# A change to a kernel

A Trainium2 kernel in raw Bass. Each change is traced through the code before it is run; then its result is given, and at the end why.

## The inputs

From the reference program:

~~~python
D_MODEL = 2048
BATCH = 1
SEQ = 256
DEPTH = 2
DEC_BATCH = 8
DEC_SEQ = 8
PAST_LEN = 2048
PAGE_SIZE = 128
HEAD_DIM = 64
A_DIM = D_MODEL // 4
B_DIM = D_MODEL // 4
C_DIM = D_MODEL // 2
A_HEADS = A_DIM // HEAD_DIM
B_HEADS = B_DIM // HEAD_DIM
C_Q_HEADS = C_DIM // HEAD_DIM
C_KV_HEADS = 2
C_GROUP = C_Q_HEADS // C_KV_HEADS
MIX_DIM = A_DIM + B_DIM + C_DIM
C_KV_DIM = C_KV_HEADS * HEAD_DIM
A_BRANCHES = ((128, 1), (512, 4), (2048, 16))
A_MAX_WINDOW = 2048
C_WINDOW = 128
BLOCK = 128
ROPE_THETA = 500000.0
ROPE_DIM = HEAD_DIM // 4
B_DECAY_LORA = 96
B_AAA_LORA = 96
B_GATE_LORA = 64
B_COLS = 3 * B_DIM + B_DECAY_LORA + B_AAA_LORA + B_GATE_LORA
IN_COLS = 3 * A_DIM + B_COLS + C_DIM + 2 * C_KV_DIM
IN_SPLITS = (A_DIM, 2 * A_DIM, 3 * A_DIM, 3 * A_DIM + B_COLS, 3 * A_DIM + B_COLS + C_DIM, 3 * A_DIM + B_COLS + C_DIM + C_KV_DIM)
B_SPLITS = (B_DIM, 2 * B_DIM, 3 * B_DIM, 3 * B_DIM + B_DECAY_LORA, 3 * B_DIM + B_DECAY_LORA + B_AAA_LORA)
~~~

The reference program's inputs, by name, type and shape:

~~~text
x_prompt: float32 [1, 256, 2048]
x_sample: float32 [8, 8, 2048]
cache_a_k: float32 [2, 8, 2048, 8, 64]
cache_a_v: float32 [2, 8, 2048, 8, 64]
cache_c_k: float32 [2, 8, 128, 2, 64]
cache_c_v: float32 [2, 8, 128, 2, 64]
state_b_wkv: float32 [2, 8, 8, 64, 64]
state_b_shift: float32 [2, 8, 1792]
g_mix: float32 [2, 2048]
w_in: float32 [2, 2048, 4608]
w_out: float32 [2, 2048, 2048]
b_mu: float32 [2, 1792]
b_w0: float32 [2, 512]
b_w2: float32 [2, 96, 512]
b_a0: float32 [2, 512]
b_a2: float32 [2, 96, 512]
b_g2: float32 [2, 64, 512]
b_k_k: float32 [2, 512]
b_k_a: float32 [2, 512]
b_r_k: float32 [2, 512]
b_lnx_w: float32 [2, 512]
b_lnx_b: float32 [2, 512]
c_sink: float32 [2, 2, 8]
g_ffn: float32 [2, 2048]
w_gate: float32 [2, 2048, 5632]
w_up: float32 [2, 2048, 5632]
w_down: float32 [2, 5632, 2048]
g_final: float32 [2048]
~~~

## The kernel

This version passes the check below. Parts that the changes do not touch are left out, as marked.

~~~python
import math
from contextlib import ExitStack
import numpy as np
import concourse.bass as bass
from concourse import mybir
ALU = mybir.AluOpType
ACT = mybir.ActivationFunctionType
AX_X = mybir.AxisListType.X
F32 = mybir.dt.float32
F32R = mybir.dt.float32r
P = 128
D = 2048
DEPTH = 2
SEQ = 256
NB = 8
TS = 8
NS = NB * TS
TOK = SEQ + NS
KT = D // P
HD = 64
DFF = 5632
FC = 11
NCH = DFF // P // FC
# ... lines 24 to 27 left out
NEG = -1.0e30
DECAY = -math.exp(-0.5)
QA, KA, VA, BR, QC, KC, VC = 0, 4, 8, 12, 26, 34, 35
# ... lines 31 to 36 stand in the diff
        a = np.asarray(a, np.float64).reshape(a.shape[0], -1)
        full = np.zeros((P, a.shape[1]))
        full[:a.shape[0]] = a
# ... lines 40 to 89 left out
    for size in LEVELS:
        put(f"lev{size}", pair(size))
    for name, size in (("P", 64), ("S", TS)):
# ... lines 93 to 99 left out
    def __call__(self, sem, by=1):
        self.n[id(sem)] = self.n.get(id(sem), 0) + by
        return self.n[id(sem)]
def segments():
    out, n = [], 0
# ... lines 105 to 111 stand in the diff
    return out
def build(nc, I, O, at):
    ctx = ExitStack()
    with ctx:
# ... lines 116 to 120 left out
        def place(name, shape, offset, dt=F32):
            return nc.alloc_sbuf_tensor_at(name, shape, dt, offset=offset)
        ncon = max(o + n for o, n in at.values())
        RX, RC, RP, RH, RW = region(20480), region(ncon * 4), region(46080), region(40960), region(49152)
        RS, RM = region(31744), region(1440)
        xT = place("xT", [P, KT, TOK], RX)
        con = place("con", [P, ncon], RC)
        par = place("par", [P, N_PAR], RM)
# ... lines 129 to 132 left out
        pT = place("pT", [P, NP_TILES, TOK], RP)
        hh = place("hh", [P, KT, TOK], RH, F32R)
        hl = place("hl", [P, KT, TOK], RH + 20480, F32R)
        sq = place("sq", [P, KT, TOK], RH + 20480)
# ... lines 137 to 144 stand in the diff
        ht = [place(f"ht{i}", [P, 4, TOK], RP + 32000 + 5120 * i) for i in range(2)]
        ssum = place("ssum", [P, TOK], RP + 42240)
        rsb = place("rsb", [P, TOK], RP + 43520)
        prow = place("prow", [N_PAR, P], RP)
        srow = place("srow", [NB * 14, P], RP + 512)
# ... lines 150 to 158 left out
        S0T = place("S0T", [P, NB, 4, P], RH + 17920)
        RKm = place("RKm", [P, 1024], RH + 34304)
        dA, dB, dK, dR, gg, e1, e2, yy = (place(n, [P, 4, TOK], RW + 5120 * i) for i, n in enumerate(
            ("dA", "dB", "dK", "dR", "gg", "e1", "e2", "yy")))
        vt, at_, bt, kt_ = (place(n, [P, 512], RW + 25600 + 2048 * i) for i, n in enumerate(("vt", "at_", "bt", "kt_")))
# ... lines 164 to 177 stand in the diff
        shr = place("shr", [126, P], RW + 35840)
        cK = [place(f"cK{i}", [P, 10, 512], RH if i == 0 else RW) for i in range(2)]
# ... lines 180 to 201 left out
        ssk = [place(f"ssk{i}", [P, 2], RS + 30016 + 64 * i) for i in range(2)]
        snk = place("snk", [P, 1], RS + 30144)
        PS = ctx.enter_context(nc.psum_tensor("PS", [P, 8, 512], F32))
        def C(name, rows=P, cols=None):
# ... lines 206 to 215 stand in the diff
        sem = {n: ctx.enter_context(nc.semaphore("s_" + n)) for n in names}
        segs = segments()
        block = ctx.enter_context(nc.Block())
        landed, count = {}, 0
        for (l, kind, c, n0, blocks, kts, nd) in segs:
            landed[n0] = count
            count += 16 * nd * (blocks // 2)
        def start_of(l, kind, c=0):
            return next(x[3] for x in segs if x[:3] == (l, kind, c))
        def seg(l, kind, c=0):
            return next(x for x in segs if x[:3] == (l, kind, c))
# ... lines 227 to 230 left out
        def _(sp):
            want = Tally()
            outs = Tally()
            def load(j, l, kind, c, b):
                r = raw[j]
                inc = sem[f"w{j}"]
                if kind in ("in", "inkv"):
                    w = I["w_in"][l].rearrange("(k p) n -> p k n", p=P)
                    c0 = 0 if kind == "in" else KC * P
                    sp.dma_start(r[:], w[:, :, bass.ds(b * P + c0, P)]).then_inc(inc, 16)
                elif kind == "inq":
                    w = I["w_in"][l].rearrange("(k p) n -> p k n", p=P)
                    for half in range(2):
                        sp.dma_start(r[:, :, half * HD:(half + 1) * HD],
                                     w[:, :, bass.ds(b * HD + (QC * P + half * 512), HD)]).then_inc(inc, 16)
                elif kind == "out":
                    w = I["w_out"][l]
                    sp.dma_start(r[:, 0:8], w[0:1024].rearrange("(k p) n -> p k n", p=P)[:, :, bass.ds(b * P, P)]).then_inc(inc, 16)
                    for half in range(2):
                        rows = w[1024 + 512 * half:1536 + 512 * half].rearrange("(k p) n -> p k n", p=HD)
                        sp.dma_start(r[half * HD:(half + 1) * HD, 8:16], rows[:, :, bass.ds(b * P, P)]).then_inc(inc, 16)
                elif kind == "down":
                    w = I["w_down"][l][c * FC * P:(c + 1) * FC * P].rearrange("(k p) n -> p k n", p=P)
                    sp.dma_start(r[:, 0:FC], w[:, :, bass.ds(b * P, P)]).then_inc(inc, 16)
            def load_gu(j, l, c, i):
                w = I["w_gate" if j == 0 else "w_up"][l].rearrange("(k p) n -> p k n", p=P)
                sp.dma_start(raw[j][:], w[:, :, bass.ds(i * P + c * FC * P, P)]).then_inc(sem[f"w{j}"], 16)
            def stream(l, kind, c=0):
                _, _, _, n0, blocks, kts, nd = seg(l, kind, c)
                def pair(i, first):
                    for j in range(2):
                        if not (first and n0 == 0):
                            sp.wait_ge(sem["wl"], 2 * i + (n0 + j - 1))
                        load_gu(j, l, c, i) if kind == "gu" else load(j, l, kind, c, 2 * i + j)
                pair(0, True)
# ... lines 266 to 275 stand in the diff
                for name, r0, n in (("g_mix", G_MIX, 16), ("g_ffn", G_FFN, 16), ("b_mu", MU, 14), ("b_w0", W0, 4),
                                    ("b_a0", A0, 4), ("b_k_k", KK, 4), ("b_k_a", KA_, 4), ("b_r_k", RK_, 4),
                                    ("b_lnx_w", LNW, 4), ("b_lnx_b", LNB, 4)):
                    sp.dma_start(prow[r0:r0 + n, :], I[name][l].rearrange("(r c) -> r c", c=P)).then_inc(sem["par"], 16)
                sp.dma_start(prow[G_FIN:G_FIN + 16, :], I["g_final"].rearrange("(r c) -> r c", c=P)).then_inc(sem["par"], 16)
                sp.dma_start(srow[:], I["state_b_shift"][l].rearrange("b (r c) -> (b r) c", c=P)).then_inc(sem["par"], 16)
                sp.dma_start(sink[:], I["c_sink"][l].rearrange("k g -> (k g)").rearrange("(o n) -> o n", o=1).broadcast_to([P, 16])).then_inc(sem["par"], 16)
                sp.wait_ge(sem["zero"], 2 * l + 1)
                sp.dma_start(lora[0][0:LORA_W, :], I["b_w2"][l]).then_inc(sem["lora"], 16)
                sp.dma_start(lora[1][96:128, :], I["b_a2"][l][0:32]).then_inc(sem["lora"], 16)
                sp.dma_start(lora[2][0:64, :], I["b_a2"][l][32:96]).then_inc(sem["lora"], 16)
                sp.dma_start(lora[3][64:128, :], I["b_g2"][l]).then_inc(sem["lora"], 16)
                for b in range(NB):
                    for h2 in range(2):
                        sp.dma_start(S0in[h2 * HD:(h2 + 1) * HD, b, :, h2 * HD:(h2 + 1) * HD],
                                     I["state_b_wkv"][l, b].rearrange("(f h) i j -> h i f j", h=2)[h2]).then_inc(sem["s0"], 16)
# ... lines 292 to 297 left out
                sp.wait_ge(sem["Soc"], 9 * l + 9)
                for h2 in range(2):
                    for b in range(NB):
                        sp.dma_start(O["new_wkv_sample"][l, b].rearrange("(f h) i j -> h i f j", h=2)[h2],
                                     Sout[h2 * HD:(h2 + 1) * HD, b]).then_inc(sem["souts"], 16)
                    sp.dma_start(O["new_wkv_prompt"][l, 0].rearrange("(f h) i j -> h i f j", h=2)[h2],
                                 SoutP[h2 * HD:(h2 + 1) * HD]).then_inc(sem["souts"], 16)
                def cache(b, which):
# ... lines 306 to 312 left out
                    sp.dma_start(small[b % 2][:], I["cache_c_" + which.lower()][l, b].rearrange("r h d -> r (h d)")).then_inc(s, 16)
# ... lines 314 to 318 left out
                sp.dma_start(snk[:], I["c_sink"][l].rearrange("k g -> (k g)").unsqueeze(1).unsqueeze(2).broadcast_to([16, TS, 1])).then_inc(sem["snk"], 16)
# ... lines 320 to 328 left out
                def next_keys(b):
                    sp.wait_ge(sem["sc"], 13 * (NB * l + b - 1))
# ... lines 331 to 339 left out
                    next_keys(b)
                for b in (4, 5, 6, 7):
# ... lines 342 to 352 stand in the diff
                    sp.dma_start(O["y_prompt"][0, q * P:(q + 1) * P, :], yout[q][:]).then_inc(sem["fin"], 16)
                else:
                    sp.dma_start(O["y_sample"].rearrange("b t d -> (b t) d"), yout[2][0:NS, :]).then_inc(sem["fin"], 16)
# ... lines 356 to 359 left out
        def _(pool):
            for l in range(DEPTH):
                if l:
                    pool.wait_ge(sem["ev"], layer_first[l])
                for i in range(4):
                    pool.memset(lora[i][:], 0.0)
                pool.memset(S0in[:], 0.0).then_inc(sem["zero"], 1)
                pool.wait_ge(sem["xm"], l + 1)
                pool.memset(S0P[:], 0.0)
# ... lines 369 to 374 stand in the diff
                    z = pool.memset(qdC[i][:], 0.0)
                z.then_inc(sem["qz"], 1)
                pool.wait_ge(sem["qz"], l + 1)
                pool.wait_ge(sem["rope"], l + 1)
                for q in range(NB // 2):
# ... lines 380 to 382 left out
                    for h2 in range(2):
                        rows = slice(h2 * HD, h2 * HD + HD)
                        for f in range(4):
                            c0 = (2 * f + h2) * TS
# ... lines 387 to 391 left out
        def _(act):
            want = Tally()
            def take(name, by=1):
                act.wait_ge(sem[name], want(sem[name], by))
            def split(n0, i, j, kts, nd):
                act.wait_ge(sem[f"w{j}"], 16 * nd * i + (landed[n0] + 16 * nd))
                if not (n0 == 0 and isinstance(i, int) and i == 0):
                    act.wait_ge(sem["mm"], 2 * i + (n0 + j - 1))
                act.activation(wh[j][:, 0:kts], raw[j][:, 0:kts], ACT.Copy).then_inc(sem["wh"], 1)
            def stream(l, kind, c=0, ready=False, ahead=None):
                _, _, _, n0, blocks, kts, nd = seg(l, kind, c)
                if not ready:
                    split(n0, 0, 0, kts, nd)
                def pair(i, last):
                    split(n0, i, 1, kts, nd)
                    if kind == "gu":
                        act.wait_ge(sem["mm"], 2 * i + (n0 + 1))
                        act.activation(ge[:], PS[:, 0, 0:TOK], ACT.Exp, scale=-1.0).then_inc(sem["gexp"], 1)
                    if not last:
                        split(n0, i + 1, 0, kts, nd)
                    elif ahead:
                        _, _, _, m0, _, k2, d2 = seg(*ahead)
                        split(m0, 0, 0, k2, d2)
                if blocks > 2:
                    with act.Fori(0, blocks // 2 - 1) as i:
                        pair(i, False)
                pair(blocks // 2 - 1, True)
# ... lines 419 to 427 left out
                    act.activation(hh[:, 4 * g:4 * g + 4], ht[g % 2][:], ACT.Copy).then_inc(sem["hh"], 1)
            for q in range(12):
                take("xtr")
                nt = P if q < 8 else NS
                tau, k0 = q // 4, q % 4 * 4
# ... lines 433 to 435 left out
            for l in range(DEPTH):
                if l:
                    act.wait_ge(sem["ev"], layer_first[l])
# ... lines 439 to 455 left out
                act.activation(gg[:], PS[:, 0:4, 0:TOK], ACT.Copy).then_inc(sem["gc"], 1)
# ... lines 457 to 461 left out
                for r in range(8):
                    take("st")
                    act.activation(S0T[:, r], PS[:, 4 + r % 4, :].rearrange("p (f i) -> p f i", f=4), ACT.Copy).then_inc(sem["stc"], 1)
                for tau in range(3):
                    nt = P if tau < 2 else NS
                    for q, dst in enumerate((vt, at_, bt, kt_)):
# ... lines 468 to 479 stand in the diff
                        rows, cols = slice(h2 * HD, h2 * HD + HD), slice(h2 * HD, h2 * HD + HD)
                        src = PS[rows, 4 + r % 4, :].rearrange("p (f j) -> p f j", f=4)[:, :, cols]
                        dst = Sout[rows, r] if r < 8 else SoutP[rows]
                        a = act.activation(dst, src, ACT.Copy)
                    a.then_inc(sem["Soc"], 1)
                root(e1)
                act.wait_ge(sem["souts"], 16 * 18 * (l + 1))
                for q in range(9):
# ... lines 488 to 490 left out
                    act.activation(tk[q % 3][0:nt, q // 3, :], PS[0:nt, q % 6, 0:n], ACT.Copy).then_inc(sem["kvc"], 1)
                for u in range(24 + 3):
                    if u < 24:
                        take("nmx")
                        for q in range(2):
                            cols = slice(0, P) if q == 0 else slice(P, 384)
# ... lines 497 to 502 left out
                    if 2 <= u < 26:
# ... lines 504 to 507 left out
                        act.activation(ppt[v % 2][:], PS[:, 2 + v % 2, 0:384], ACT.Copy).then_inc(sem["ptc"], 1)
# ... lines 509 to 515 left out
                def key_tiles(q):
                    for b in (2 * q, 2 * q + 1):
                        for m in range(13):
                            n = QUADS[m // 4][1] * P if m < 12 else P
                            take("ktp")
                            if NB * l + b or m >= 3:
                                act.wait_ge(sem["sc"], 13 * (NB * l + b) + m - 2)
                            act.activation(ktr[m % 3 if m < 12 else 0][:, 0:n], PS[:, 4 + (13 * b + m) % 2, 0:n], ACT.Copy).then_inc(sem["ktc"], 1)
# ... lines 524 to 533 left out
                for q in range(NB // 2):
# ... lines 535 to 538 left out
                    for r in range(4):
# ... lines 540 to 546 left out
                        else:
                            bank = PS[:, 7, :].rearrange("p (b k c) -> p b k c", b=2, k=2)
                            act.activation(ptC[:, :, 0], bank[:, :, 0], ACT.Copy)
                            a = act.activation(ptC[0:NS, :, 1], bank[0:NS, :, 1], ACT.Copy)
# ... lines 551 to 567 stand in the diff
        @block.vector
        def _(dve):
            want = Tally()
            def take(name, by=1):
                dve.wait_ge(sem[name], want(sem[name], by))
            def done(ins, name="dve"):
                ins.then_inc(sem[name], 1)
                dve.wait_ge(sem[name], want(sem[name]))
            tt, ts, stt = dve.tensor_tensor, dve.tensor_scalar, dve.scalar_tensor_tensor
            def split(n, j, kts):
                dve.wait_ge(sem["wh"], n + 1)
                tt(wl[j][:, 0:kts], raw[j][:, 0:kts], wh[j][:, 0:kts].bitcast(F32), ALU.subtract).then_inc(sem["wl"], 1)
            def stream(l, kind, c=0, ready=False, ahead=None):
                _, _, _, n0, blocks, kts, nd = seg(l, kind, c)
                tile0 = {"in": 0, "inq": QC, "inkv": KC}.get(kind, 0)
                if not ready:
                    split(n0, 0, kts)
                def drain(i, j):
                    if kind in ("in", "inq", "inkv"):
                        dve.wait_ge(sem["mm"], 2 * i + (n0 + j + 1))
                        dve.tensor_copy(pT[:, bass.ds(2 * i + (tile0 + j), 1), :].rearrange("p o t -> p (o t)"), PS[:, j, 0:TOK]).then_inc(sem["ev"], 1)
                    elif kind in ("out", "down"):
                        dve.wait_ge(sem["mm"], 2 * i + (n0 + j + 1))
                        x = xT[:, bass.ds(2 * i + j, 1), :].rearrange("p o t -> p (o t)")
                        tt(x, x, PS[:, j, 0:TOK], ALU.add).then_inc(sem["ev"], 1)
                    elif j == 0:
                        pairs = (l * NCH + c) * FC
                        dve.wait_ge(sem["gexp"], i + (pairs + 1))
                        ts(gt[:], ge[:], 1.0, None, ALU.add).then_inc(sem["act"], 1)
                        dve.wait_ge(sem["act"], 5 * (i + pairs) + 1)
                        dve.reciprocal(gt[:], gt[:]).then_inc(sem["act"], 1)
                        dve.wait_ge(sem["act"], 5 * (i + pairs) + 2)
                        tt(gt[:], gt[:], PS[:, 0, 0:TOK], ALU.mult).then_inc(sem["ev"], 1)
                    else:
# ... lines 602 to 609 stand in the diff
                        dve.wait_ge(sem["ev"], 2 * i + (n0 + 2))
                        tt(lo, ga[:], hi.bitcast(F32), ALU.subtract).then_inc(sem["act"], 2)
                def pair(i, last):
                    split(2 * i + (n0 + 1), 1, kts)
                    drain(i, 0)
                    if not last:
                        split(2 * i + (n0 + 2), 0, kts)
                    elif ahead:
                        _, _, _, m0, _, k2, _ = seg(*ahead)
                        split(m0, 0, k2)
                    drain(i, 1)
                if blocks > 2:
                    with dve.Fori(0, blocks // 2 - 1) as i:
                        pair(i, False)
                pair(blocks // 2 - 1, True)
                dve.wait_ge(sem["ev"], n0 + blocks)
            def rms():
# ... lines 627 to 629 left out
                done(ts(rsb[:], PS[:, 2, 0:TOK], 1.0 / D, 1e-6, ALU.mult, ALU.add), "vr")
                take("sd")
# ... lines 632 to 643 stand in the diff
                return x[0:nt, 0:8 * nt].rearrange("p (b h t) -> p b h t", b=2, h=4)
            def mask(name, nt):
                return C(name, nt, nt).unsqueeze(1).unsqueeze(1).broadcast_to([nt, 2, 4, nt])
            def halves():
                return [slice(0, HD), slice(HD, P)]
            def rwkv(l):
# ... lines 650 to 717 left out
                for tau in range(3):
                    c0, nt = tau * P, P if tau < 2 else NS
                    kind = "P" if tau < 2 else "S"
# ... lines 721 to 725 left out
                    done(dve.tensor_copy(heads(MT, nt), banks(4, nt)), "Gc")
# ... lines 727 to 730 left out
                    done(tt(heads(TT, nt), heads(TT, nt), mask("ident", nt), ALU.add))
                    take("G")
                    tt(heads(NTm, nt), banks(0, nt), mask("strict" + kind, nt), ALU.mult)
                    take("G")
# ... lines 735 to 753 stand in the diff
                            done(tt(S0P[:], S0P[:], ps, ALU.add))
                            ch = 2 * tau + c
                            done(tt(S0P[:], S0P[:], pc[:, :, ch:ch + 1].broadcast_to([P, 4, P]), ALU.mult))
                            done(tt(S0P[:], S0P[:], C("headones").unsqueeze(1).broadcast_to([P, 4, P]), ALU.mult), "SP")
                    take("Y")
                    if tau == 0:
# ... lines 760 to 773 stand in the diff
                        s0 = S0T[rows, :, f, h2 * HD:h2 * HD + HD]
# ... lines 775 to 780 stand in the diff
                done(tt(e1[:], yy[:], yy[:], ALU.mult), "ysq")
                take("gv")
# ... lines 783 to 790 left out
                dve.wait_ge(sem["Soc"], 9 * (l + 1))
                done(tt(pT[:, BR:BR + 4], yy[:], gg[:], ALU.mult), "rw")
            def attention(l):
# ... lines 794 to 854 left out
                for q in range(NB // 2):
                    if q < NB // 2 - 1:
                        scores(q + 1)
                    if q:
# ... lines 859 to 869 stand in the diff
                done(dve.tensor_copy(shf[:].rearrange("p b k -> p (b k)"), PS[:, 7, 0:NB * 14]))
                done(ts(npar[:], par[:, W0:W0 + 8], -1.0, None, ALU.mult), "parc")
# ... lines 872 to 874 left out
                stream(l, "in", ahead=(l, "inq"))
                stream(l, "inq", ready=True, ahead=(l, "inkv"))
# ... lines 877 to 887 stand in the diff
            done(a, "ht")
            for q in range(12):
                tau, k0 = q // 4, q % 4 * 4
                nt = P if tau < 2 else NS
                take("fint")
                dve.tensor_copy(yout[tau][0:nt, k0 * P:(k0 + 4) * P], PS[0:nt, q % 4, :]).then_inc(sem["finc"], 1)
        @block.tensor
        def _(pe):
            want = Tally()
            def take(name, by=1):
# ... lines 898 to 912 stand in the diff
                        a.then_inc(sem["mm"], 1)
                pair(0, True)
                if blocks > 2:
# ... lines 916 to 921 stand in the diff
                return PS[0:nt, b + h // 4, (h % 4) * nt:(h % 4 + 1) * nt]
            def head(x, h, nt):
                return x[0:nt, h * nt:(h + 1) * nt]
            def rwkv(l):
                take("shc")
                tr(PS[0:126, 2, 0:P], shc[:].rearrange("p b k -> p (b k)")).then_inc(sem["sht"], 1)
                pe.wait_ge(sem["lora"], 64 * (l + 1))
# ... lines 929 to 952 left out
                pe.wait_ge(sem["s0"], 16 * 16 * (l + 1))
# ... lines 954 to 961 left out
                for tau in range(3):
                    c0, nt = tau * P, P if tau < 2 else NS
                    cols = slice(c0, c0 + nt)
                    for q, x in enumerate((xm[:, 8:12], dA, dB, dK)):
                        for f in range(4):
                            a = tr(PS[0:nt, q, f * P:(f + 1) * P], x[:, f, cols])
                        a.then_inc(sem["tok"], 1)
                    take("exd")
                    def gram(b, x, y):
# ... lines 971 to 973 left out
                        a.then_inc(sem["G"], 1)
                    gram(4, dB, eA)
                    gram(6, dA, eB)
                    take("tokc", 4)
                    gram(0, dK, eA)
                    gram(2, dB, eR)
                    take("Gc")
# ... lines 981 to 997 stand in the diff
                    a.then_inc(sem["TA"], 1)
                    for h in range(8):
                        a = mm(PS[0:nt, 5, h * HD:(h + 1) * HD], head(NTm, h, nt), vt[0:nt, h * HD:(h + 1) * HD])
                    a.then_inc(sem["NV"], 1)
# ... lines 1002 to 1004 left out
                    a.then_inc(sem["TNV"], 1)
                    take("TAc")
                    ybank = lambda f, a0, a1: PS[:, 0, f * nt + a0:f * nt + a1]
                    if tau < 2:
                        for c in range(2):
# ... lines 1010 to 1014 left out
                            a.then_inc(sem["U"], 1)
# ... lines 1016 to 1018 left out
                            for f in range(4):
                                fc = slice(f * P, (f + 1) * P)
                                mm(PS[:, 1, fc], bt[r, fc], uu[r, fc], True, False)
                                a = mm(PS[:, 1, fc], kt_[r, fc], vt[r, fc], False, True)
                            a.then_inc(sem["Sm"], 1)
                        if tau == 1:
# ... lines 1025 to 1040 stand in the diff
                        mm(out, uu[0:nt, h * HD:(h + 1) * HD], head(RBm, h, nt), False, False)
                        a = mm(out, vt[0:nt, h * HD:(h + 1) * HD], head(RKm, h, nt), False, True)
                    a.then_inc(sem["Y"], 1)
                    take("Yc")
                for f in range(4):
                    take("ux")
# ... lines 1047 to 1054 stand in the diff
                    if r >= 4:
                        pe.wait_ge(sem["Soc"], 9 * l + r - 3)
                    for f in range(4):
                        a = tr(PS[:, 4 + r % 4, f * P:(f + 1) * P], S0T[:, r, f] if r < 8 else S0P[:, f])
                    a.then_inc(sem["So"], 1)
# ... lines 1060 to 1062 left out
            def attention(l):
                take("rw")
                tiles = list(range(QA, VA)) + list(range(QC, VC))
                for u, tile in enumerate(tiles):
                    if u >= 4:
                        pe.wait_ge(sem["rotc"], len(tiles) * l + u - 3)
                    mm(PS[:, 4 + u % 4, 0:TOK], C("rot"), pT[:, tile]).then_inc(sem["rot"], 1)
# ... lines 1070 to 1078 left out
                for u in range(24 + 3):
                    if u < 24:
# ... lines 1081 to 1085 left out
                        mm(PS[:, u % 2, P:384], pT[rows, qt, P:SEQ], pT[rows, kt, 0:SEQ]).then_inc(sem["S"], 1)
# ... lines 1087 to 1130 left out
                            a.then_inc(sem["sc"], 1)
# ... lines 1132 to 1149 left out
                            pe.wait_ge(sem["bo"], 4 * l + q)
# ... lines 1151 to 1184 left out
            pe.wait_ge(sem["con"], 16)
            pe.wait_ge(sem["x"], 48)
            for q in range(12):
                tau, k0 = q // 4, q % 4 * 4
# ... lines 1189 to 1195 left out
            for l in range(DEPTH):
                pe.wait_ge(sem["par"], 16 * 13 * (l + 1))
# ... lines 1198 to 1205 stand in the diff
                rwkv(l)
                attention(l)
# ... lines 1208 to 1218 stand in the diff
                tau, k0 = q // 4, q % 4 * 4
                nt = P if tau < 2 else NS
# ... lines 1221 to 1234 left out
def kernel(**inputs):
# ... lines 1236 to 1238 left out
    con, at = constants()
    arrays = {"in_con": con}
    handles = {"con": nc.dram_tensor("in_con", con.shape, F32, kind="ExternalInput").ap()}
# ... lines 1242 to 1249 left out
~~~

## The check

Each version is built for the chip and then run in the instruction-level simulator with its race detector on. The run must end, and the outputs must be finite and agree with the reference within bounds. A version can fail by a data race, a semaphore race, a deadlock, NaN or inf, wrong values, a read of memory that it has not written, or a refusal by the build. The simulator fills memory that was never written with NaN and refuses most reads of bytes that still belong to an earlier tile.

## Change 1, to the kernel above

~~~diff
--- before.py
+++ after.py
@@ -31,6 +31,7 @@
 NP_TILES = 36
 G_MIX, G_FFN, MU, W0, A0, KK, KA_, RK_, LNW, LNB, G_FIN, N_PAR = 0, 16, 32, 46, 50, 54, 58, 62, 66, 70, 74, 90
 LEVELS = (2, 4, 8, 16, 32)
+FFN = [("gu", 0)] + [x for c in range(1, NCH) for x in (("gu", c), ("down", c - 1))] + [("down", NCH - 1)]
 def constants():
     parts, at = [], {}
     def put(name, a):
@@ -105,7 +106,7 @@
     for l in range(DEPTH):
         for kind, c, blocks, kt, nd in (
             [("in", 0, 26, KT, 1), ("inq", 0, 8, KT, 2), ("inkv", 0, 2, KT, 1), ("out", 0, 16, KT, 3)]
-            + [x for c in range(NCH) for x in (("gu", c, 2 * FC, KT, 1), ("down", c, 16, FC, 1))]
+            + [(kind, c, 2 * FC, KT, 1) if kind == "gu" else (kind, c, 16, FC, 1) for kind, c in FFN]
         ):
             out.append((l, kind, c, n, blocks, kt, nd))
             n += blocks
@@ -137,8 +138,8 @@
         raw = [place(f"raw{i}", [P, KT, P], RW + 8192 * i) for i in range(2)]
         wh = [place(f"wh{i}", [P, KT, P], RW + 16384 + 8192 * i, F32R) for i in range(2)]
         wl = [place(f"wl{i}", [P, KT, P], RW + 32768 + 8192 * i, F32R) for i in range(2)]
-        ah = place("ah", [P, FC, TOK], RP, F32R)
-        al = place("al", [P, FC, TOK], RP + 14080, F32R)
+        ah = [place(f"ah{i}", [P, FC, TOK], (RP, RS)[i], F32R) for i in range(2)]
+        al = [place(f"al{i}", [P, FC, TOK], (RP, RS)[i] + 14080, F32R) for i in range(2)]
         ge = place("ge", [P, TOK], RP + 28160)
         gt = place("gt", [P, TOK], RP + 29440)
         ga = place("ga", [P, TOK], RP + 30720)
@@ -164,14 +165,15 @@
         S0P = place("S0P", [P, 4, P], RW + 40960)
         uu, tnv, nvs = (place(n, [P, 512], RW + 43008 + 2048 * i) for i, n in enumerate(("uu", "tnv", "nvs")))
         eA, eB, eR = (place(n, [P, 4, 2, P], RP + 20480 + 4096 * i) for i, n in enumerate(("eA", "eB", "eR")))
+        mk = [place(f"mk{i}", [P, NB, P], RP + 20480 + 4096 * i) for i in range(2)]
+        mkd = [[place(f"mkd{i}{j}", [P, NB, P + TS], RP + 20480 + 4096 * i + 4 * NS * j) for j in range(2)] for i in range(2)]
         pc = place("pc", [P, 4, 12], RP + 20480 + 12288)
         MT, WT, TT, ET, ZZ, NTm, RBm = (place(n, [P, 1024], RS + 4096 * i) for i, n in enumerate(
             ("MT", "WT", "TT", "ET", "ZZ", "NTm", "RBm")))
         tat = place("tat", [P, 512], RS + 28672)
-        u1s = place("u1s", [P, 4, NS], RS + 30720)
         lora = [place(f"lora{i}", [P, 512], RS + 2048 * i) for i in range(4)]
         S0in = place("S0in", [P, NB, 4, P], RS + 8192)
-        ux, vx = (place(n, [NS, 2, NB, HD], RS + 12288 + 4096 * i) for i, n in enumerate(("ux", "vx")))
+        ux, vx = ([place(f"{n}{j}", [NS, 2, NB, HD], RS + (12288, 0)[j] + 4096 * i) for j in range(2)] for i, n in enumerate(("ux", "vx")))
         Sout = place("Sout", [P, NB, 4, HD], RS)
         SoutP = place("SoutP", [P, 4, HD], RS + 8192)
         stmp = place("stmp", [P, 512], RS + 20480)
@@ -206,10 +208,10 @@
             o, n = at[name]
             return con[0:rows, o:o + (cols or n)]
         ident = C("ident")
-        names = """con x par lora s0 cK0 cK1 cV0 cV1 w0 w1 wh wl mm ev gexp al
+        names = """con con2 x par lora s0 cK0 cK1 cV0 cV1 w0 w1 wh wl mm ev gexp al
             xtr xtc sq ssum nmm ht hh hl part parc
             zero xm shc sht shrc th sg z aa zexp aexp g gc ksq kss rkp rks clr expd abkr bon st stc
-            tok tokc exd G Gc et Z Zc TZ TW TA TAc NV NVc TNV U Y0 Uc Sm SP Y Yc U1 U1c ux Se SF So Soc
+            tok tokc exd G Gc et Z Zc TZ TW TA TAc NV NVc TNV U Y0 Uc Sm SP Y Yc mz mk U1 U1c ux Se SF So Soc
             gn ysq gv vr sd rw rot rotc kv kvc qz qbd
             S sm nmx pex pn PT ptc O oc
             rope snk ktp ktc sc bS smb bnm bex pt2 ptd pv1 om sel bo mix dve act fin fint finc out souts pool""".split()
@@ -266,10 +268,11 @@
                 if blocks > 2:
                     with sp.Fori(1, blocks // 2) as i:
                         pair(i, False)
-            sp.dma_start(con[:], I["con"]).then_inc(sem["con"], 16)
+            sp.dma_start(con[:, 0:P], I["con"][:, 0:P]).then_inc(sem["con"], 16)
             for q in range(2):
                 sp.dma_start(xin[:, q, :], I["x_prompt"][0, q * P:(q + 1) * P, :]).then_inc(sem["x"], 16)
             sp.dma_start(xin[0:NS, 2, :], I["x_sample"].rearrange("b t d -> (b t) d")).then_inc(sem["x"], 16)
+            sp.dma_start(con[:, P:ncon], I["con"][:, P:ncon]).then_inc(sem["con2"], 16)
             for l in range(DEPTH):
                 if l:
                     sp.wait_ge(sem["ev"], layer_first[l])
@@ -342,11 +345,10 @@
                     next_values(b)
                 sp.wait_ge(sem["out"], 16 * 12 * (l + 1))
                 sp.wait_ge(sem["souts"], 16 * 18 * (l + 1))
-                sp.wait_ge(sem["mix"], 4 * l + 4)
+                sp.wait_ge(sem["sc"], 13 * NB * (l + 1))
                 stream(l, "out")
-                for c in range(NCH):
-                    stream(l, "gu", c)
-                    stream(l, "down", c)
+                for kind, c in FFN:
+                    stream(l, kind, c)
             for q in range(3):
                 sp.wait_ge(sem["finc"], 4 * (q + 1))
                 if q < 2:
@@ -369,6 +371,9 @@
                 pool.memset(eA[:], 0.0)
                 pool.memset(eB[:], 0.0)
                 pool.memset(eR[:], 0.0).then_inc(sem["zero"], 1)
+                pool.wait_ge(sem["G"], 15 * (l + 1))
+                pool.memset(mk[0][:], 0.0)
+                pool.memset(mk[1][:], 0.0).then_inc(sem["mz"], 1)
                 pool.wait_ge(sem["rw"], l + 1)
                 for i in range(2):
                     pool.memset(qdA[i][:], 0.0)
@@ -468,12 +473,13 @@
                         take("tok")
                         act.activation(dst[0:nt, :], PS[0:nt, q, :], ACT.Copy).then_inc(sem["tokc"], 1)
                     for size in LEVELS if tau < 2 else LEVELS[:2]:
-                        take("Z")
-                        act.activation(ZZ[0:nt, 0:8 * nt].rearrange("p (b n) -> p b n", b=2), PS[0:nt, 6:8, 0:4 * nt], ACT.Copy).then_inc(sem["Zc"], 1)
+                        for hf in range(2):
+                            take("Z")
+                            act.activation(ZZ[0:nt, hf * 4 * nt:(hf + 1) * 4 * nt], PS[0:nt, 6 + hf, 0:4 * nt], ACT.Copy).then_inc(sem["Zc"], 1)
                     take("TA")
                     act.activation(tat[:, 0:4 * nt], PS[:, 4, 0:4 * nt], ACT.Copy).then_inc(sem["TAc"], 1)
-                take("U1")
-                act.activation(u1s[:], PS[:, 7, 0:256].rearrange("p (f t) -> p f t", f=4), ACT.Copy).then_inc(sem["U1c"], 1)
+                take("U1", 4)
+                act.activation(nvs[NS:2 * NS, :], PS[NS:2 * NS, 7, :], ACT.Copy).then_inc(sem["U1c"], 1)
                 for r in range(9):
                     take("So")
                     for h2 in range(2):
@@ -551,17 +557,17 @@
                         a.then_inc(sem["ptd"], 1)
                     if q < NB // 2 - 1:
                         exps(q + 1)
+                act.wait_ge(sem["bo"], 4 * (l + 1))
+                _, _, _, n0, _, kts, nd = seg(l, "out")
+                split(n0, 0, 0, kts, nd)
                 for g, t0 in enumerate((QA, BR, QC, QC + 4)):
-                    act.wait_ge(sem["bo"], 4 * (l + 1))
                     act.activation(hh[:, 4 * g:4 * g + 4], pT[:, t0:t0 + 4], ACT.Copy).then_inc(sem["hh"], 1)
-                act.wait_ge(sem["mix"], 4 * l + 4)
-                stream(l, "out")
+                stream(l, "out", ready=True)
                 act.wait_ge(sem["ev"], start_of(l, "gu", 0))
                 squares()
                 hi_parts()
-                for c in range(NCH):
-                    stream(l, "gu", c, ready=c > 0, ahead=(l, "down", c))
-                    stream(l, "down", c, ready=True, ahead=(l, "gu", c + 1) if c < NCH - 1 else None)
+                for i, (kind, c) in enumerate(FFN):
+                    stream(l, kind, c, ready=i > 0, ahead=(l, *FFN[i + 1]) if i + 1 < len(FFN) else None)
             act.wait_ge(sem["ev"], segs[-1][3] + segs[-1][4])
             squares()
             root(rsb)
@@ -602,8 +608,8 @@
                         pairs = (l * NCH + c) * FC
                         dve.wait_ge(sem["mm"], 2 * i + (n0 + 2))
                         dve.wait_ge(sem["ev"], 2 * i + (n0 + 1))
-                        hi = ah[:, bass.ds(i, 1), :].rearrange("p o t -> p (o t)")
-                        lo = al[:, bass.ds(i, 1), :].rearrange("p o t -> p (o t)")
+                        hi = ah[c % 2][:, bass.ds(i, 1), :].rearrange("p o t -> p (o t)")
+                        lo = al[c % 2][:, bass.ds(i, 1), :].rearrange("p o t -> p (o t)")
                         tt(hi, gt[:], PS[:, 1, 0:TOK], ALU.mult).then_inc(sem["act"], 1)
                         tt(ga[:], gt[:], PS[:, 1, 0:TOK], ALU.mult).then_inc(sem["ev"], 1)
                         dve.wait_ge(sem["act"], 5 * (i + pairs) + 3)
@@ -632,12 +638,17 @@
                 done(dve.reciprocal(rsb[:], rsb[:]))
             def norm(g0):
                 rms()
-                for g in range(4):
+                def scaled(g):
                     for k in range(4):
                         a = stt(ht[g % 2][:, k], xT[:, 4 * g + k], par[:, g0 + 4 * g + k:g0 + 4 * g + k + 1], rsb[:], ALU.mult, ALU.mult)
                     done(a, "ht")
+                scaled(0)
+                scaled(1)
+                for g in range(4):
                     take("hh")
                     done(tt(hl[:, 4 * g:4 * g + 4], ht[g % 2][:], hh[:, 4 * g:4 * g + 4].bitcast(F32), ALU.subtract), "hl")
+                    if g < 2:
+                        scaled(g + 2)
             def banks(b, nt):
                 return PS[0:nt, b:b + 2, 0:4 * nt].rearrange("p b (h t) -> p b h t", h=4)
             def heads(x, nt):
@@ -735,19 +746,41 @@
                     tt(heads(RBm, nt), banks(2, nt), mask("incl" + kind, nt), ALU.mult)
                     take("G")
                     done(tt(heads(RKm, nt), banks(4, nt), mask("incl" + kind, nt), ALU.mult))
-                    for size in LEVELS if tau < 2 else LEVELS[:2]:
-                        done(tt(heads(ET, nt), heads(MT, nt), mask(f"lev{size}", nt), ALU.mult), "et")
-                        take("TZ")
-                        tt(heads(TT, nt), heads(TT, nt), banks(0, nt), ALU.subtract)
-                        done(tt(heads(WT, nt), heads(WT, nt), banks(2, nt), ALU.subtract), "TW")
+                    levels = LEVELS if tau < 2 else LEVELS[:2]
+                    quad = lambda x, hf: x[0:nt, hf * 4 * nt:(hf + 1) * 4 * nt].rearrange("p (h t) -> p h t", h=4)
+                    qbank = lambda b, hf: PS[0:nt, b + hf, 0:4 * nt].rearrange("p (h t) -> p h t", h=4)
+                    def corner(size, hf):
+                        m = C(f"lev{size}", nt, nt).unsqueeze(1).broadcast_to([nt, 4, nt])
+                        done(tt(quad(ET, hf), quad(MT, hf), m, ALU.mult), "et")
+                    corner(levels[0], 0)
+                    corner(levels[0], 1)
+                    for i, size in enumerate(levels):
+                        last = i == len(levels) - 1
+                        for hf in range(2):
+                            take("TZ")
+                            if not last:
+                                tt(quad(TT, hf), quad(TT, hf), qbank(0, hf), ALU.subtract)
+                            done(tt(quad(WT, hf), quad(WT, hf), qbank(2, hf), ALU.subtract), "TW")
+                            if not last:
+                                corner(levels[i + 1], hf)
                     take("NV")
                     done(dve.tensor_copy(nvs[0:nt, :], PS[0:nt, 5, :]), "NVc")
                     take("TNV")
                     done(dve.tensor_copy(tnv[0:nt, :], PS[0:nt, 6, :]))
                     for c in range(2) if tau < 2 else range(1):
                         r = slice(c * HD, c * HD + HD)
-                        take("U")
-                        done(stt(uu[r, :], PS[r, 7 if tau < 2 else 1, :], -1.0, tnv[r, :], ALU.mult, ALU.subtract), "Uc")
+                        if tau < 2:
+                            take("U")
+                        else:
+                            dve.wait_ge(sem["TAc"], 3 * (l + 1))
+                            take("mz")
+                            for f in range(4):
+                                if f >= 2:
+                                    dve.wait_ge(sem["U1"], 4 * l + f - 1)
+                                dve.tensor_copy(mkd[f % 2][0][:, :, 0:TS], tat[:, f * NS:(f + 1) * NS].rearrange("p (b t) -> p b t", b=NB))
+                                done(dve.tensor_copy(mkd[f % 2][1][:, :, 0:TS], dR[:, f, SEQ:TOK].rearrange("p (b t) -> p b t", b=NB)), "mk")
+                            take("U1", 4)
+                        done(stt(uu[r, :], PS[r, 7, :], -1.0, tnv[r, :], ALU.mult, ALU.subtract), "Uc")
                         if tau < 2:
                             take("Sm")
                             ps = PS[:, 1, :].rearrange("p (f i) -> p f i", f=4)
@@ -760,14 +793,15 @@
                         dve.wait_ge(sem["out"], 16 * 12 * l + 32)
                     done(dve.tensor_copy(yy[:, :, c0:c0 + nt], PS[:, 0, 0:4 * nt].rearrange("p (f t) -> p f t", f=4)), "Yc")
                 own = C("own", NS).unsqueeze(2).broadcast_to([NS, NB, HD])
-                for f in range(4):
-                    if f:
-                        dve.wait_ge(sem["Se"], 4 * l + f)
+                def expand(f):
                     for h2 in range(2):
                         cols = slice((2 * f + h2) * HD, (2 * f + h2 + 1) * HD)
-                        tt(ux[:, h2], uu[0:NS, cols].unsqueeze(1).broadcast_to([NS, NB, HD]), own, ALU.mult)
-                        a = tt(vx[:, h2], vt[0:NS, cols].unsqueeze(1).broadcast_to([NS, NB, HD]), own, ALU.mult)
+                        tt(ux[f % 2][:, h2], uu[0:NS, cols].unsqueeze(1).broadcast_to([NS, NB, HD]), own, ALU.mult)
+                        a = tt(vx[f % 2][:, h2], vt[0:NS, cols].unsqueeze(1).broadcast_to([NS, NB, HD]), own, ALU.mult)
                     done(a, "ux")
+                expand(0)
+                expand(1)
+                for f in range(4):
                     take("Se")
                     for h2, rows in enumerate(halves()):
                         tmp = stmp[rows, :].rearrange("p (b i) -> p b i", b=NB)
@@ -775,6 +809,8 @@
                         done(tt(tmp, s0, PS[rows, 2 + f % 2, :].rearrange("p (b i) -> p b i", b=NB), ALU.add))
                         a = tt(s0, tmp, pc[rows, f, 4:12].unsqueeze(2).broadcast_to([HD, NB, HD]), ALU.mult)
                     done(a, "SF")
+                    if f < 2:
+                        expand(f + 2)
                 take("gn")
                 done(ts(e1[:], PS[:, 0:4, 0:TOK], 1.0 / HD, None, ALU.mult))
                 done(tt(yy[:], yy[:], e1[:], ALU.subtract))
@@ -859,11 +895,13 @@
                         outputs(q - 1)
                     weighted(q)
                 outputs(NB // 2 - 1)
+                split(start_of(l, "out"), 0, KT)
                 for g, t0 in enumerate((QA, BR, QC, QC + 4)):
                     take("hh")
                     if g == 0:
                         dve.wait_ge(sem["oc"], 24 * (l + 1))
                     done(tt(hl[:, 4 * g:4 * g + 4], pT[:, t0:t0 + 4], hh[:, 4 * g:4 * g + 4].bitcast(F32), ALU.subtract), "mix")
+            dve.wait_ge(sem["con2"], 16)
             for l in range(DEPTH):
                 take("part")
                 dve.tensor_copy(par[:], PS[:, 6, 0:N_PAR])
@@ -877,11 +915,10 @@
                 stream(l, "inkv", ready=True)
                 rwkv(l)
                 attention(l)
-                stream(l, "out")
+                stream(l, "out", ready=True)
                 norm(G_FFN)
-                for c in range(NCH):
-                    stream(l, "gu", c, ready=c > 0, ahead=(l, "down", c))
-                    stream(l, "down", c, ready=True, ahead=(l, "gu", c + 1) if c < NCH - 1 else None)
+                for i, (kind, c) in enumerate(FFN):
+                    stream(l, kind, c, ready=i > 0, ahead=(l, *FFN[i + 1]) if i + 1 < len(FFN) else None)
             rms()
             for k in range(KT):
                 a = stt(xT[:, k], xT[:, k], par[:, G_FIN + k:G_FIN + k + 1], rsb[:], ALU.mult, ALU.mult)
@@ -898,15 +935,17 @@
                 pe.wait_ge(sem[name], want(sem[name], by))
             mm = lambda out, lhsT, rhs, start=True, stop=True: pe.matmul(out, lhsT, rhs, start=start, stop=stop, skip_group_check=True)
             tr = lambda out, x: pe.transpose(out, x, con[0:x.shape[0], at["ident"][0]:at["ident"][0] + x.shape[0]])
-            def stream(l, kind, c=0):
+            def stream(l, kind, c=0, inputs=0):
                 _, _, _, n0, blocks, kts, nd = seg(l, kind, c)
-                xh, xl = (ah, al) if kind == "down" else (hh, hl)
+                xh, xl = (ah[c % 2], al[c % 2]) if kind == "down" else (hh, hl)
                 def pair(i, first):
                     for j in range(2):
                         pe.wait_ge(sem["wl"], 2 * i + (n0 + j + 1))
                         if not (first and n0 == 0):
                             pe.wait_ge(sem["ev"], 2 * i + (n0 + j - 1))
                         for k in range(kts):
+                            if first and j == 0 and k % 4 == 0 and kind in ("in", "gu") and c == 0:
+                                pe.wait_ge(sem["hl"], inputs + k // 4 + 1)
                             mm(PS[:, j, 0:TOK], wh[j][:, k], xh[:, k], k == 0, False)
                             mm(PS[:, j, 0:TOK], wh[j][:, k], xl[:, k], False, False)
                             a = mm(PS[:, j, 0:TOK], wl[j][:, k], xh[:, k], False, k == kts - 1)
@@ -916,6 +955,7 @@
                     with pe.Fori(1, blocks // 2) as i:
                         pair(i, False)
             def token_sums():
+                pe.wait_ge(sem["con2"], 16)
                 take("ssum")
                 mm(PS[:, 2, 0:TOK], C("ones"), ssum[:]).then_inc(sem["nmm"], 1)
             def bank2(b, h, nt):
@@ -981,17 +1021,20 @@
                     gram(4, dK, eR)
                     levels = LEVELS if tau < 2 else LEVELS[:2]
                     for size in levels:
-                        take("et")
-                        for h in range(8):
-                            a = mm(bank2(6, h, nt), head(ET, h, nt), head(TT, h, nt))
-                        a.then_inc(sem["Z"], 1)
-                        take("Zc")
-                        for h in range(8):
-                            mm(bank2(0, h, nt), head(WT, h, nt), head(ZZ, h, nt))
-                        for h in range(8):
-                            a = mm(bank2(2, h, nt), head(ZZ, h, nt), head(WT, h, nt))
-                        a.then_inc(sem["TZ"], 1)
-                        take("TW")
+                        for hf in range(2):
+                            take("et")
+                            for h in range(4 * hf, 4 * hf + 4):
+                                a = mm(bank2(6, h, nt), head(ET, h, nt), head(TT, h, nt))
+                            a.then_inc(sem["Z"], 1)
+                        for hf in range(2):
+                            take("Zc")
+                            if size != levels[-1]:
+                                for h in range(4 * hf, 4 * hf + 4):
+                                    mm(bank2(0, h, nt), head(WT, h, nt), head(ZZ, h, nt))
+                            for h in range(4 * hf, 4 * hf + 4):
+                                a = mm(bank2(2, h, nt), head(ZZ, h, nt), head(WT, h, nt))
+                            a.then_inc(sem["TZ"], 1)
+                    take("TW", 2 * len(levels))
                     for h in range(8):
                         r = slice(h % 2 * HD, h % 2 * HD + HD)
                         a = mm(PS[r, 4, (h // 2) * nt:(h // 2 + 1) * nt], at_[0:nt, h * HD:(h + 1) * HD], head(WT, h, nt))
@@ -1025,16 +1068,13 @@
                             take("SP")
                     else:
                         for f in range(4):
+                            take("mk")
                             for b in range(NB):
-                                a = mm(PS[:, 7, f * nt + b * TS:f * nt + (b + 1) * TS], S0T[:, b, f], tat[:, f * nt + b * TS:f * nt + (b + 1) * TS])
-                        a.then_inc(sem["U1"], 1)
-                        for f in range(4):
-                            for b in range(NB):
-                                mm(ybank(f, b * TS, (b + 1) * TS), S0T[:, b, f], dR[:, f, c0 + b * TS:c0 + (b + 1) * TS], f == 0 and b == 0, False)
+                                a = mm(PS[:, 7, f * P:(f + 1) * P], mk[f % 2][:, b], S0T[:, b, f], b == 0, b == NB - 1)
+                            a.then_inc(sem["U1"], 1)
                         take("U1c")
                         for f in range(4):
-                            a = tr(PS[0:NS, 1, f * P:(f + 1) * P], u1s[:, f])
-                        a.then_inc(sem["U"], 1)
+                            mm(ybank(f, 0, NS), nvs[NS:2 * NS, f * P:(f + 1) * P], ident[NS:2 * NS, NS:2 * NS], f == 0, False)
                         take("Uc")
                     for h in range(8):
                         out = PS[h % 2 * HD:h % 2 * HD + HD, 0, (h // 2) * nt:(h // 2 + 1) * nt]
@@ -1047,8 +1087,8 @@
                     for h2 in range(2):
                         hc = slice((2 * f + h2) * HD, (2 * f + h2 + 1) * HD)
                         out = PS[h2 * HD:h2 * HD + HD, 2 + f % 2, :]
-                        mm(out, bt[0:NS, hc], ux[:, h2].rearrange("p b i -> p (b i)"), True, False)
-                        a = mm(out, kt_[0:NS, hc], vx[:, h2].rearrange("p b i -> p (b i)"), False, True)
+                        mm(out, bt[0:NS, hc], ux[f % 2][:, h2].rearrange("p b i -> p (b i)"), True, False)
+                        a = mm(out, kt_[0:NS, hc], vx[f % 2][:, h2].rearrange("p b i -> p (b i)"), False, True)
                     a.then_inc(sem["Se"], 1)
                 take("SF", 4)
                 for r in range(9):
@@ -1198,8 +1238,7 @@
                 tr(PS[:, 6, 0:N_PAR], prow[:])
                 tr(PS[:, 7, 0:NB * 14], srow[:]).then_inc(sem["part"], 1)
                 token_sums()
-                pe.wait_ge(sem["hl"], 8 * l + 4)
-                stream(l, "in")
+                stream(l, "in", inputs=8 * l)
                 stream(l, "inq")
                 stream(l, "inkv")
                 pe.wait_ge(sem["ev"], start_of(l, "out"))
@@ -1208,11 +1247,10 @@
                 pe.wait_ge(sem["mix"], 4 * l + 4)
                 stream(l, "out")
                 token_sums()
-                pe.wait_ge(sem["hl"], 8 * l + 8)
-                for c in range(NCH):
-                    stream(l, "gu", c)
-                    pe.wait_ge(sem["act"], 5 * FC * (l * NCH + c + 1))
-                    stream(l, "down", c)
+                for i, (kind, c) in enumerate(FFN):
+                    if kind == "down":
+                        pe.wait_ge(sem["act"], 5 * FC * (l * NCH + c + 1))
+                    stream(l, kind, c, inputs=0 if i else 8 * l + 4)
             token_sums()
             pe.wait_ge(sem["ht"], 8 * DEPTH + 1)
             for q in range(12):
~~~

### Trace

1. Hunks in order.
- `FFN` lists gu0, gu1, down0, gu2, down1, gu3, down2, down3. `segments()` uses it.
- `ah`/`al` become pairs, in RP and RS.
- `mk`/`mkd` are laid over eA/eB. `u1s` goes, and `ux`/`vx` are doubled.
- Semaphores con2, mz and mk are new. The con load is split in two.
- SP waits on `sc` instead of `mix`, and follows FFN order.
- Pool zeroes `mk` after `G`.
- ACT copies ZZ by halves, copies bank 7 rows 64 to 127 into `nvs`, and splits "out" early.
- DVE: `ah[c % 2]`, `norm` reordered, inversion by halves, mask copies, `expand`, early split.
- PE: hl waits per group, half levels, masked U1 matmuls, an identity matmul into bank 0.

2. Do the FFN counts still agree? NCH = 5632/128/11 = 4. gu still runs c = 0..3 in order, so `pairs = (l * NCH + c) * FC` stays continuous for `gexp` and `act` (1+1+1+2 = 5 per pair). down0 waits `act` >= 55 at l=0, and only DVE increments it, in order. `landed` and n0 are built from the same list that every engine walks. gu2 writes `ah[0]` only after mm >= its n0+2, which PE reaches after down0's reads. That is ordered.

3. gu0 to gu1 now follow directly, sharing `ge`, `gt` and `ga`. The first block of gu1 waits ev >= n0-1, which is the tick of gu0's last `gt*PS0`, issued after `ge` was read. ACT's Exp waits for that block's mm. The next pair's DVE step waits `act` >= 5k+1, which includes the previous `lo`. No overlap arises.

4. Space: one ah is 11*320*4 = 14080 bytes, so `al[1]` ends at RS+28160, below 31744. The next layer's lora and S0in memsets wait `ev` at `layer_first[l]`, whose definition is left out.

5. Con: PE transposes before con2 read `at["ident"]`. Whether ident fills columns 0..127 depends on left-out constants. DVE waits con2 before its layers, and PE waits it in `token_sums`. ACT reads of con are not shown.

6. Early weights: SP loads raw into RW+0..16384 after sc >= 104(l+1). `cK[1]` covers RW+0..20480, and all its keys are consumed by then. wh[0] starts at RW+16384 and is written after bo >= 4(l+1). wl[0] follows wh. The offsets of cV and small are left out. The DVE split gives wl = n0+1, and PE still waits `mix`. SP's first waits, wl >= n0-1 and n0, are already met, so no cycle appears.

7. Norm: `scaled(0)`, `scaled(1)`, then scaled(2) after group 0's hh and hl. The reader of `ht[0]` has finished. PE waits hl at inputs+1..+4 for k = 0, 4, 8, 12 in the first block. hl group g implies hh group g through DVE's take. Layer totals stay at 8.

8. Inversion, by hand for 5 levels. DVE posts et 1, 2. PE writes banks 6 and 7 and posts Z 1, 2. ACT copies each half and posts Zc 1, 2. PE writes banks 0 and 2 and posts TZ 1, then banks 1 and 3 and posts TZ 2. DVE subtracts and posts TW 1, then et 3. Level 2 on PE takes et 3, which stands behind DVE's reads of banks 0 and 2. ACT's rewrite of ZZ half 0 follows a Z issued after PE's earlier ZZ reads. et: 2+2*4 = 10 made, 10 taken. TW: 10, taken by `take("TW", 2 * len(levels))`. For the sample tile it is 4 and 4. The last TT update is skipped. TA reads WT, while the TNV lines are left out.

9. Masks: mk[i] is 8*128*4 = 4096 bytes, and mk0 and mk1 cover eA and eB exactly. Block b of mkd starts at 136b elements = 128b+8b, so b=7 fills columns 56..63, and j=1 adds 64 for columns 120..127. The highest byte written is 256+7*544+32 = 4096, inside the slot. Five grams by three tiles give G = 15(l+1), so the last eA/eB reads are complete before Pool's memset, and DVE takes mz. For f=2 DVE waits U1 >= 4l+1, so mk[0] has been read. The off-diagonal zeros survive. TAc >= 3(l+1) covers tat.

10. Bank 7 for f = 0..3: start at b==0 clears bits, not data, as the Trainium skill's PSUM page states, and finished columns are not accumulated again. Rows 0..63 hold U1[t,i], rows 64..127 hold the dR product. DVE reads `PS[r, 7, :]` on rows 0..63 while ACT reads rows 64..127. Is that a bank conflict? The PSUM page says different quadrants of one bank may be accessed together, and these are quadrants 0 and 1 against 2 and 3.

11. Identity step: lhsT `nvs[64:128, fP..]` and rhs `ident[64:128, 64:128]` give out[i,t] = nvs[64+t, i], [128,64], the layout `ybank` needs. f==0 alone starts, so the rest overwrite cleared columns, and uu/vt then accumulate. nvs rows 64..127 were last read by tile 1's TNV, before U1 on PE. ACT's U1c orders the write before the read. U is no longer made or taken for the sample tile.

12. The identity matmuls use row tile 64 and the following `uu[0:NS]` matmuls row tile 0, both into bank 0. The PSUM page warns that different row tiles may not touch one bank at once. `take("Uc")` waits on DVE's uu, not on the completion of the identity matmuls, so nothing explicit separates them. PE matmuls start and complete in program order, so values accumulate correctly unless collisions are modelled. This stays open.

13. ux/vx: slot 1 at RS+0..8192 lies over MT and WT, last used before Y, which DVE took. Sout lies there too, but ACT writes it after So, behind SF 4. expand(2) follows Se 1 and SF 1, and PE's f=2 write of bank 2 waits ux 3, behind DVE's read of it. S0T is rewritten after U1 4.

14. Forecast: no printed line yields a lost order, a stuck wait or a wrong index. The riskiest new access is the mk overlay on eA/eB, closed by `pool.wait_ge(sem["G"], 15 * (l + 1))` with DVE's `take("mz")`. The residual doubts are the row-tile adjacency in bank 0 and the left-out placements of cV and ident. A pass is expected.

Verdict before the run: it passes the check (chance of passing: 77 in 100).

### Result

The version read memory that it had not written, or went out of bounds.

~~~text
RuntimeError: Attempt to read data for sbuf tensor mk0_111 (id: 68) accessed memory that's potentially conflicting with
  - mkd00_113 (line 123, 
~~~

## Trying a fix

The message refuses a read of `mk0_111` because its bytes conflict with `mkd00_113`; the listing is cut after "line 123,", the `alloc_sbuf_tensor_at` line in `place`. Both names start at RP+20480. Pool zeroes 4096 bytes through `mk[0]`, DVE then writes the diagonal through `mkd[0][0]` and `mkd[0][1]`, and the U1 matmul reads `mk[f % 2][:, b]`. Step 9 proves addresses and order, but the written bytes now belong to the `mkd` tensors. The added `mkd` declaration and its two copies set this off; all four views have the slip. Each view also declares 8*136*4 = 4352 bytes, past the 4096-byte slot. A repair can place the same elements through `mk` itself. Retargeting the copies does that without extra space or another semaphore.

~~~diff
--- before.py
+++ after.py
@@ -167,5 +167,4 @@
         eA, eB, eR = (place(n, [P, 4, 2, P], RP + 20480 + 4096 * i) for i, n in enumerate(("eA", "eB", "eR")))
         mk = [place(f"mk{i}", [P, NB, P], RP + 20480 + 4096 * i) for i in range(2)]
-        mkd = [[place(f"mkd{i}{j}", [P, NB, P + TS], RP + 20480 + 4096 * i + 4 * NS * j) for j in range(2)] for i in range(2)]
         pc = place("pc", [P, 4, 12], RP + 20480 + 12288)
         MT, WT, TT, ET, ZZ, NTm, RBm = (place(n, [P, 1024], RS + 4096 * i) for i, n in enumerate(
@@ -778,6 +777,10 @@
                                 if f >= 2:
                                     dve.wait_ge(sem["U1"], 4 * l + f - 1)
-                                dve.tensor_copy(mkd[f % 2][0][:, :, 0:TS], tat[:, f * NS:(f + 1) * NS].rearrange("p (b t) -> p b t", b=NB))
-                                done(dve.tensor_copy(mkd[f % 2][1][:, :, 0:TS], dR[:, f, SEQ:TOK].rearrange("p (b t) -> p b t", b=NB)), "mk")
+                                flat = mk[f % 2][:].rearrange("p b k -> p (b k)")
+                                for j, src in enumerate((tat[:, f * NS:(f + 1) * NS], dR[:, f, SEQ:TOK])):
+                                    diag = flat[:, j * NS:j * NS + (NB - 1) * (P + TS)].rearrange("p (b w) -> p b w", b=NB - 1)
+                                    dve.tensor_copy(diag[:, :, 0:TS], src[:, 0:NS - TS].rearrange("p (b t) -> p b t", b=NB - 1))
+                                    a = dve.tensor_copy(mk[f % 2][:, NB - 1, (j + 1) * NS - TS:(j + 1) * NS], src[:, NS - TS:NS])
+                                done(a, "mk")
                             take("U1", 4)
                         done(stt(uu[r, :], PS[r, 7, :], -1.0, tnv[r, :], ALU.mult, ALU.subtract), "Uc")
~~~

Writer and reader now use one tensor. The first seven blocks span 7*136 = 952 elements from 0 or 64, ending at most at 1016 of 1024; block 7 goes separately to columns 56..63 and 120..127. The last of four copies posts `mk`, so each f still gives one tick. Pool's zeros keep their owner. The risk left is a hidden fault later, in the early "out" weights or the left-out placements, which this run never reached. Chance of passing: 77 in 100.

The patched version passed the check.

The pass confirms that the refusal came from zeroing and reading under one name and writing under another; the patched version was not run on a chip. The patch only quiets the check: the same elements get the same values, in the same order between engines. It keeps the masked matmuls whole and gives up one thing, since each f now takes four DVE copies in place of two.

## Why change 1 failed

The check's own text decides this case: most reads of bytes that still belong to an earlier tile are refused, whatever the semaphores say. Before the change PE read `tat` and `dR` directly in the sample tile, so no masked copy lay under a second name.

Only the checker objects to this overlay. The failing code ordered memset, copies and matmuls by `mz` and `mk`, and the reuse of each slot by `U1`, so the same bytes would arrive in `mk` on a chip (not run).

The trace in hindsight. Step 9 went wrong. Its address arithmetic and its order were both correct, and it took the two as enough. It never asked under which name PE reads. It also checked only the bytes written, not the extent declared for each view.

Step 14 repeated the error by closing the overlay with `G` and `mz`, which give order but not ownership.

Step 12 left the row-tile change in bank 0 open. The patched version does not touch it and so has it too. The Trainium skill's PSUM page quotes the rule that different row tiles may not access one bank at the same time, and reports an error measured for two row tiles of one tiling mode in one bank and quadrant.

To carry over. When a change lays several named allocations over the same SBUF bytes to get a strided view, check that each read uses the same allocation that last wrote those bytes; semaphore order and right addresses do not satisfy this checker.
